# A change to a kernel

A Trainium2 kernel in Tile. Each change is traced through the code before it is run; then its result is given, and at the end why.

## The inputs

From the reference program:

~~~python
D_MODEL = 2048
BATCH = 1
SEQ = 256
DEPTH = 1
D_MIX = D_MODEL
RET_HEADS = 4
RET_DK = 256
RET_DV = 256
RET_CHUNK = 128
ROPE_BASE = 10000.0
NSA_HEADS = 8
NSA_KV_GROUPS = 2
NSA_HPG = NSA_HEADS // NSA_KV_GROUPS
NSA_DH = 128
CMP_LEN = 32
CMP_STRIDE = 16
SEL_LEN = 64
SEL_TOPK = 16
SEL_Q_BLOCK = 64
WIN = 512
WIN_Q_BLOCK = 128
N_BRANCH = 3
REL_BUCKETS = 32
REL_MAX_DIST = 128
D_FF = 5632
EPS = 1e-6
NEG = -1e30
FORCE = 1e4
RET_W = RET_HEADS * RET_DV
NSA_W = NSA_HEADS * NSA_DH
KV_W = NSA_KV_GROUPS * NSA_DH
IN_SPLITS = [RET_HEADS * RET_DK, RET_HEADS * RET_DK, RET_W, RET_W, NSA_W,
             KV_W, KV_W, KV_W, KV_W, KV_W, KV_W, NSA_HEADS * N_BRANCH]
D_IN = sum(IN_SPLITS)
kernel_name = "hymba_retnet_nsa_macaron_block"
_drawn_inputs = setup_inputs
def setup_inputs(seed: int = 0) -> dict:
    key = jax.random.key(seed)
    ks = jax.random.split(key, 24)
    f32 = jnp.float32
    def nrm(k, shape, scale):
        return jax.random.normal(k, shape, f32) * scale
    def gain(k, shape):
        return 1.0 + 0.05 * jax.random.normal(k, shape, f32)
    L, dh = CMP_LEN, NSA_DH
    return {
        "x": nrm(ks[0], (BATCH, SEQ, D_MODEL), 1.0),
        "ffn1_norm": gain(ks[1], (DEPTH, D_MODEL)),
        "ffn1_w1": nrm(ks[2], (DEPTH, D_MODEL, D_FF), D_MODEL ** -0.5),
        "ffn1_w3": nrm(ks[3], (DEPTH, D_MODEL, D_FF), D_MODEL ** -0.5),
        "ffn1_w2": nrm(ks[4], (DEPTH, D_FF, D_MODEL), D_FF ** -0.5),
        "mix_norm": gain(ks[5], (DEPTH, D_MODEL)),
        "w_in": nrm(ks[6], (DEPTH, D_MODEL, D_IN), D_MODEL ** -0.5),
        "ret_gn_gain": gain(ks[7], (DEPTH, RET_W)),
        "cmp_pe_k": nrm(ks[8], (DEPTH, L, dh), 0.1),
        "cmp_w1_k": nrm(ks[9], (DEPTH, L, dh, dh), (L * dh) ** -0.5),
        "cmp_w2_k": nrm(ks[10], (DEPTH, dh, dh), dh ** -0.5),
        "cmp_pe_v": nrm(ks[11], (DEPTH, L, dh), 0.1),
        "cmp_w1_v": nrm(ks[12], (DEPTH, L, dh, dh), (L * dh) ** -0.5),
        "cmp_w2_v": nrm(ks[13], (DEPTH, dh, dh), dh ** -0.5),
        "w_out": nrm(ks[14], (DEPTH, D_MIX, D_MODEL), D_MIX ** -0.5),
        "ffn2_norm": gain(ks[15], (DEPTH, D_MODEL)),
        "ffn2_w1": nrm(ks[16], (DEPTH, D_MODEL, D_FF), D_MODEL ** -0.5),
        "ffn2_w3": nrm(ks[17], (DEPTH, D_MODEL, D_FF), D_MODEL ** -0.5),
        "ffn2_w2": nrm(ks[18], (DEPTH, D_FF, D_MODEL), D_FF ** -0.5),
        "rel_bias": nrm(ks[19], (NSA_HEADS, REL_BUCKETS), 0.5),
        "final_norm": gain(ks[20], (D_MODEL,)),
    }
def setup_inputs(seed=0):
    import zlib
    import numpy as np
    out = dict(_drawn_inputs(seed))
    spreads = {}
    factors = {'ret_gn_gain': 3.027, 'cmp_pe_k': 31.297, 'cmp_pe_v': 3.189, 'ffn2_norm': 3.023}
    for name, (base, spread) in spreads.items():
        noise = np.random.default_rng([zlib.crc32(name.encode()), seed]).standard_normal(out[name].shape)
        drawn = base * np.exp(spread * noise) if base else spread * noise
        out[name] = __import__('jax').numpy.asarray(drawn.astype(out[name].dtype))
    for name, factor in factors.items():
        out[name] = (out[name] * factor).astype(out[name].dtype)
    return out
~~~

## The kernel

This version passes the check below.

~~~python
import numpy as np
import concourse.bass as bass
import concourse.tile as tile
from concourse import mybir
from concourse.masks import make_identity
F32 = mybir.dt.float32
F32R = mybir.dt.float32r
BF16 = mybir.dt.bfloat16
AF = mybir.ActivationFunctionType
ALU = mybir.AluOpType
AX = mybir.AxisListType
P = 128
D = 2048
S = 256
FF = 5632
KT = D // P
FB = FF // P
CH = 4
RH = 4
G = 2
HPG = 4
NCMP = 15
EPS = 1e-6
NEG = -1e30
WMAX = 1120
SCALE = 128 ** -0.5
WARM = 10
def _blocks_a(w, cols):
    n = len(cols)
    out = np.empty((n, 4, P, 4, 256), np.float32)
    for i, c in enumerate(cols):
        out[i] = w[:, c:c + 256].reshape(4, 4, P, 256).transpose(0, 2, 1, 3)
    return out.reshape(n * 4, P, 1024)
def _blocks_b(w, c0, rows=None):
    k = w.shape[0]
    return w[:, c0:c0 + 512].reshape(k // 256, 2, P, 512).transpose(0, 2, 1, 3).reshape(k // 256, P, 1024)
def _chunks(w):
    return np.concatenate([_blocks_b(w, 512 * c) for c in range(CH)])
def _layout(i):
    a = {}
    x = i["x"][0]
    a["x"] = np.ascontiguousarray(x)
    a["xt"] = np.ascontiguousarray(x.T.reshape(KT, P, S).transpose(1, 0, 2))
    for f in ("ffn1", "ffn2"):
        both = np.stack([i[f"{f}_{n}"][0].reshape(KT, P, FB, P) for n in ("w1", "w3")])
        first = both[:, :, :, :2].reshape(2, 8, 2, P, 2, P).transpose(1, 3, 2, 4, 0, 5).reshape(8, P, 1024)
        rest = both[:, :, :, 2:].reshape(2, CH, 4, P, FB - 2, P).transpose(4, 1, 3, 2, 0, 5).reshape(-1, P, 1024)
        a[f"{f}_w13"] = np.concatenate([first, rest])
        a[f"{f}_w2"] = _chunks(i[f"{f}_w2"][0])
    a["gains"] = np.ascontiguousarray(
        np.stack([i[n][0].reshape(KT, P).T for n in ("ffn1_norm", "mix_norm", "ffn2_norm")], axis=1))
    w = i["w_in"][0]
    cols = [5120, 5376, 5632, 6144] + [4096 + 256 * j for j in range(4)]
    for h in range(RH):
        cols += [256 * h, 1024 + 256 * h]
    a["win_a"] = _blocks_a(w, cols)
    vg = np.concatenate([w[:, 5888:6144], w[:, 6656:6680]], axis=1)
    a["win_vg"] = np.ascontiguousarray(vg.reshape(4, 4, P, 280).transpose(0, 2, 1, 3).reshape(4, P, 1120))
    a["win_vw"] = _blocks_a(w, [6400])
    a["win_b"] = np.concatenate([_blocks_b(w, c) for c in (2048, 2560, 3072, 3584)])
    wo = i["w_out"][0]
    a["wout"] = _chunks(np.concatenate([wo[1024:], wo[:1024]]))
    for n in "kv":
        a[f"cw1{n}"] = np.ascontiguousarray(
            i[f"cmp_w1_{n}"][0].reshape(2, 4, 4, P, P).transpose(1, 3, 2, 0, 4).reshape(4, P, 1024))
        a[f"cw2{n}"] = np.ascontiguousarray(i[f"cmp_w2_{n}"][0])
    a["pe"] = np.ascontiguousarray(np.stack([i["cmp_pe_k"][0].T, i["cmp_pe_v"][0].T], axis=1))
    a["gn"] = np.ascontiguousarray(i["ret_gn_gain"][0].reshape(8, P).T)
    a["fin"] = np.ascontiguousarray(i["final_norm"])
    a["relb"] = np.ascontiguousarray(np.tile(i["rel_bias"].T, (3, 1)))
    return a
def _bucket(n):
    n = np.maximum(n, 0)
    nf = np.maximum(n, 1).astype(np.float32)
    large = 16 + (np.log(nf / np.float32(16)) / np.float32(np.log(8.0)) * np.float32(16)).astype(np.int32)
    return np.where(n < 16, n, np.minimum(large, 31))
def _constants():
    import ml_dtypes
    c = {}
    half = 128
    inv = np.float32(10000.0) ** (-np.arange(half, dtype=np.float32) / np.float32(half))
    ang = np.arange(S, dtype=np.float32)[None, :] * inv[:, None].astype(np.float32)
    c["cs"] = np.stack([np.cos(ang), np.sin(ang)], axis=1).astype(np.float32)
    lg = np.log(1.0 - 2.0 ** (-5.0 - np.arange(RH)))
    d = np.arange(S)[None, :] - np.arange(P)[:, None]
    dec = np.where(d >= 0, np.exp(np.maximum(d, 0)[None] * lg[:, None, None]), 0.0) / 16.0
    c["dec"] = np.ascontiguousarray(dec.transpose(1, 0, 2)).astype(np.float32)
    r = np.arange(512) - 256
    oh = np.zeros((97, 512), np.float32)
    for part in range(3):
        oh[32 * part + _bucket(r), np.arange(512)] = (r >= 0)
    oh[96] = np.where(r < 0, NEG, 0.0)
    c["oh"] = np.stack([oh, oh[:, ::-1]], axis=1).astype(ml_dtypes.bfloat16)
    q = np.arange(P)[:, None]
    c["cmask"] = (q >= 16 * np.arange(16)[None, :] + 31).astype(np.float32)
    return c
class Weights:
    LOADS, SPLITS = 4, 2
    def __init__(self, nc, pool, specs):
        self.nc, self.pool, self.specs = nc, pool, specs
        self.raw, self.parts = {}, {}
        self.at = self.loaded = self.split = 0
        self.side = {}
    def pieces(self, j, n):
        return [slice(0, n // 2), slice(n // 2, n)] if j == 0 else [slice(0, n)]
    def load(self):
        ap, n = self.specs[self.loaded]
        t = self.pool.tile([P, WMAX], F32, tag="raw", bufs=self.LOADS, name="raw")
        for s in self.pieces(self.loaded, n):
            self.nc.sync.dma_start(t[:, s], ap[:, s])
        self.raw[self.loaded] = t
        self.loaded += 1
    def divide(self):
        j = self.split
        while self.loaded <= j:
            self.load()
        _, n = self.specs[j]
        raw = self.raw.pop(j)
        hi = self.pool.tile([P, WMAX], F32R, tag="hi", bufs=3, name="hi")
        lo = self.pool.tile([P, WMAX], F32R, tag="lo", bufs=3, name="lo")
        for s in self.pieces(j, n):
            self.nc.scalar.copy(hi[:, s], raw[:, s])
            self.nc.vector.tensor_tensor(lo[:, s], raw[:, s], hi[:, s].bitcast(F32), op=ALU.subtract)
        self.parts[j] = (hi, lo)
        self.split += 1
    def later(self, n, fn):
        self.side.setdefault(self.at + n, []).append(fn)
    def next(self):
        n = len(self.specs)
        while self.split < min(n, self.at + 1 + self.SPLITS):
            self.divide()
        while self.loaded < min(n, self.at + self.LOADS):
            self.load()
        for fn in self.side.pop(self.at, []):
            fn()
        got = self.parts.pop(self.at)
        self.at += 1
        return got
def program(tc, I, out):
    nc = tc.nc
    with (
        tc.tile_pool(name="keep", bufs=1) as keep,
        tc.tile_pool(name="wp", bufs=1) as wp,
        tc.tile_pool(name="st", bufs=2) as st,
        tc.tile_pool(name="ps", bufs=4, space=bass.MemoryType.PSUM) as pp,
        tc.tile_pool(name="dr", bufs=1, space=bass.MemoryType.DRAM) as dr,
    ):
        body(tc, nc, I, out, keep, wp, st, pp, dr)
def body(tc, nc, I, out, keep, wp, st, pp, dr):
    def ps(name):
        return pp.tile([P, 512], F32, tag="ps", name=name)
    def pm(name):
        return pp.tile([P, 512], F32, tag="pm", name=name)
    def tt(o, a, b, op):
        return nc.vector.tensor_tensor(o, a, b, op=op)
    specs = []
    def add(name, idx, n=1024):
        specs.append((I[name][idx], n))
    def add_pair(na, a, nb, b):
        for k in range(3):
            add(na, 4 * a + k)
        for k in range(3):
            add(nb, 4 * b + k)
        add(na, 4 * a + 3)
        add(nb, 4 * b + 3)
    def add_ffn(f):
        for t in range(FB * CH):
            add(f"{f}_w13", t)
        for t in range(CH * 22):
            add(f"{f}_w2", t)
    add_ffn("ffn1")
    add_pair("win_a", 0, "win_a", 1)
    for t in range(8, 16):
        add("win_a", t)
    for j, n in enumerate("kv"):
        for t in range(4):
            add("win_a", 16 + 4 * j + t)
            add(f"cw1{n}", t)
    for t in range(24, 32):
        add("win_a", t)
    for t in range(4):
        add("win_vg", t, 1120)
    for t in range(4):
        add("win_vw", t)
    for t in range(16):
        add("win_b", t)
    for h in range(RH):
        for t in range(8):
            add("win_a", 32 + 8 * h + t)
    for t in range(16, 32):
        add("win_b", t)
    for t in range(32):
        add("wout", t)
    add_ffn("ffn2")
    W = Weights(nc, wp, specs)
    xs = keep.tile([P, 2, D], F32, name="xs")
    ident = keep.tile([P, P], F32, name="ident")
    ones = keep.tile([P, P], F32, name="ones")
    gains = keep.tile([P, 3, KT], F32, name="gains")
    mhalf = keep.tile([P, 16], F32, name="mhalf")
    def xt_tile(x, c, name):
        x.append(keep.tile([P, 4, 2, S], F32R, tag=f"x{c}", name=f"{name}c{c}"))
    def split_x(xt, src, xg, gain, eng=nc.vector):
        eng.tensor_tensor(xg, src, gain[:, :, None].to_broadcast(list(xg.shape)), op=ALU.mult)
        nc.scalar.copy(xt[:, :, 0, :], xg)
        tt(xt[:, :, 1, :], xg, xt[:, :, 0, :].bitcast(F32), ALU.subtract)
    x1 = []
    for c in range(CH):
        xt_tile(x1, c, "x1")
    ss1 = st.tile([P, 2, CH], F32, name="ss1", bufs=1)
    def x1_pieces(j):
        return [slice(0, 1), slice(1, 2)] if j == 0 else [slice(0, 2)]
    def x1_load(landed, j, eng=nc.sync):
        for k in x1_pieces(j):
            eng.dma_start(landed[:, j, k, :], I["xt"][:, 2 * j + k.start:2 * j + k.stop, :])
    def x1_split(landed, j):
        for k in range(2):
            c, kc = divmod(2 * j + k, 4)
            raw, gain = landed[:, j, k, :], gains[:, 0, 2 * j + k:2 * j + k + 1]
            hi, lo = x1[c][:, kc, 0, :], x1[c][:, kc, 1, :]
            nc.scalar.activation(hi, raw, AF.Copy, scale=gain)
            nc.vector.scalar_tensor_tensor(lo, raw, gain, hi.bitcast(F32), op0=ALU.mult, op1=ALU.subtract)
    nc.vector.memset(ones, 1.0)
    nc.vector.memset(mhalf, -0.5)
    warm = pm("warm")
    for k in range(WARM):
        nc.tensor.matmul(warm[:, :P], ones, ones, start=True, stop=True)
    def first_loads(fp):
        landed = fp.tile([P, KT, S], F32, tag="late", name="landed").rearrange("p (j k) s -> p j k s", k=2)
        x1_load(landed, 0, nc.scalar)
        nc.scalar.dma_start(gains, I["gains"])
        W.load()
        W.load()
        x1_load(landed, 1)
        W.load()
        x1_load(landed, 2)
        W.load()
        for j in range(3, 8):
            x1_load(landed, j)
        for t in range(2):
            nc.sync.dma_start(xs[:, t, :], I["x"][t * P:(t + 1) * P, :])
        x1_split(landed, 0)
        W.divide()
        W.divide()
        x1_split(landed, 1)
        for j in range(2, 8):
            W.later(j - 2, lambda j=j: x1_split(landed, j))
        for c in range(CH):
            W.later(4 + c, lambda c=c: [sumsq(ss1, t, c) for t in range(2)])
    make_identity(nc, ident)
    def sumsq(ss, t, c):
        junk = st.tile([P, 512], F32, tag="junk", name="junk", bufs=1)
        nc.scalar.activation(junk, xs[:, t, 512 * c:512 * c + 512], AF.Square, accum_out=ss[:, t, c:c + 1])
    def rsqrt(o, v, n, mul, eng=nc.gpsimd):
        eng.tensor_scalar(o, v, mul, EPS, op0=ALU.mult, op1=ALU.add)
        nc.gpsimd.tensor_tensor(o, o, mhalf[:, :n], op=ALU.pow)
    def norm_start(ss, name):
        tot = st.tile([P, 2], F32, tag="tot", name=name + "t")
        nc.vector.tensor_reduce(tot, ss, axis=AX.X, op=ALU.add)
        rs = st.tile([P, 2], F32, tag="rs", name=name + "s")
        rsqrt(rs, tot, 2, 1.0 / D)
        dg = st.tile([P, 2, P], F32, tag="xg", name=name + "d", bufs=3)
        for t in range(2):
            nc.vector.tensor_scalar(dg[:, t, :], ident, rs[:, t:t + 1], None, op0=ALU.mult)
        return rs, dg
    def norm_row(dg, name):
        pr = ps(name + "p")
        nc.tensor.matmul(pr[:, :S], ones, dg.rearrange("p t s -> p (t s)"), start=True, stop=True)
        R = st.tile([P, S], F32, tag="R", name=name + "R", bufs=1)
        nc.vector.tensor_copy(R, pr[:, :S])
        return R
    def transpose_chunk(norm, x, c, t):
        pt = ps("pt")
        pt3 = pt.rearrange("p (j k) -> p j k", j=4)
        for j in range(4):
            nc.tensor.transpose(pt3[:, j, :], xs[:, t, 512 * c + P * j:512 * c + P * j + P], ident)
        xg = st.tile([P, 4, P], F32, tag="xg", name="xg", bufs=3)
        split_x(x[c][:, :, :, t * P:(t + 1) * P], pt3, xg, gains[:, norm, 4 * c:4 * c + 4])
    def tile_a(x, accs, c):
        hi, lo = (w[:, :1024].rearrange("p (k n) -> p k n", k=4) for w in W.next())
        for k in range(4):
            xk = x[c][:, k]
            for f, acc in enumerate(accs):
                cs = slice(f * P, (f + 1) * P)
                nc.tensor.matmul(acc, hi[:, k, cs], xk.rearrange("p j s -> p (j s)"), start=(c == 0 and k == 0),
                                 stop=False, skip_group_check=True)
                nc.tensor.matmul(acc[:, :S], lo[:, k, cs], xk[:, 0, :], start=False, stop=(c == 3 and k == 3),
                                 skip_group_check=True)
    def close_a(accs, dst):
        for f, acc in enumerate(accs):
            nc.scalar.copy(dst[:, f, :], acc[:, S:])
            tt(dst[:, f, :], acc[:, :S], dst[:, f, :], ALU.add)
    def block_a(x, dst, after=None):
        accs = pm("pa"), pm("pa")
        for c in range(CH):
            tile_a(x, accs, c)
            if after:
                after()
        close_a(accs, dst)
    def pair_a(x, da, db):
        aa, ab = [(pm("pa"), pm("pa")) for _ in range(2)]
        for accs, c in [(aa, 0), (aa, 1), (aa, 2), (ab, 0), (ab, 1), (ab, 2), (aa, 3), (ab, 3)]:
            tile_a(x, accs, c)
        close_a(aa, da)
        close_a(ab, db)
    def unit_b(lhs, ntiles, kper, width, held=1):
        acc = pm("p0"), pm("p1")
        def products(i, parts, t):
            hi, lo = (x[:, :kper * width].rearrange("p (k n) -> p k n", k=kper) for x in parts)
            for k in range(kper):
                a, b = lhs(i * kper + k, t)
                first = i == 0 and k == 0
                last = i == ntiles - 1 and k == kper - 1
                nc.tensor.matmul(acc[t][:, :width], a, hi[:, k, :], start=first, stop=False)
                nc.tensor.matmul(acc[t][:, :width], a, lo[:, k, :], start=False, stop=False)
                nc.tensor.matmul(acc[t][:, :width], b, hi[:, k, :], start=False, stop=last)
        for i in range(0, ntiles - held):
            parts = W.next()
            for t in range(2):
                products(i, parts, t)
        kept = []
        for t in range(2):
            for j in range(held):
                if t == 0:
                    kept.append(W.next())
                products(ntiles - held + j, kept[j], t)
        return acc
    def lhs_x(x):
        def f(kt, t):
            c, k = divmod(kt, 4)
            return [x[c][:, k, j, t * P:(t + 1) * P] for j in range(2)]
        return f
    def up_tile(x, kt0, accs):
        nk = 8 // len(accs)
        hi, lo = (w[:, :1024].rearrange("p (k f n) -> p k f n", k=nk, n=P) for w in W.next())
        for k in range(nk):
            kt = kt0 + k
            xk = x[kt // 4][:, kt % 4]
            for f, acc in enumerate(accs):
                nc.tensor.matmul(acc, hi[:, k, f, :], xk.rearrange("p j s -> p (j s)"), start=(kt == 0), stop=False,
                                 skip_group_check=True)
                nc.tensor.matmul(acc[:, :S], lo[:, k, f, :], xk[:, 0, :], start=False, stop=(kt == KT - 1),
                                 skip_group_check=True)
    def ffn(x, get_row, row_at, finish, final=False, first=None):
        with tc.tile_pool(name="ff", bufs=1) as fp:
            hh = fp.tile([P, FB, S], F32R, name="hh")
            hl = [fp.tile([P, FB - KT, S], F32R, name="hl")]
            got = []
            if first:
                first(fp)
            def low(b):
                return hl[0][:, b, :] if b < FB - KT else hl[1][:, b - FB + KT, :]
            def gate(b, acc):
                r = fp.tile([P, 2, S], F32, tag="r", name="r", bufs=2)
                u = fp.tile([P, 2, S], F32, tag="u", name="u", bufs=2)
                for f in range(2):
                    nc.scalar.copy(r[:, f, :], acc[f][:, S:])
                    tt(u[:, f, :], acc[f][:, :S], r[:, f, :], ALU.add)
                def end():
                    tt(u, u, got[0][:, None, :].to_broadcast([P, 2, S]), ALU.mult)
                    nc.scalar.activation(r[:, 0, :], u[:, 0, :], AF.Silu)
                    tt(u[:, 1, :], u[:, 1, :], r[:, 0, :], ALU.mult)
                    nc.scalar.copy(hh[:, b, :], u[:, 1, :])
                    if b == FB - KT:
                        hl.append(fp.tile([P, KT, S], F32R, tag="late", name="hl1"))
                    tt(low(b), u[:, 1, :], hh[:, b, :].bitcast(F32), ALU.subtract)
                if got:
                    end()
                else:
                    W.later(row_at - 7 + b, end)
            W.later(row_at, lambda: got.append(get_row()))
            accs = [pm("up") for _ in range(4)]
            for i in range(8):
                up_tile(x, 2 * i, accs)
            gate(0, accs[:2])
            gate(1, accs[2:])
            for b in range(2, FB):
                accs = pm("pu"), pm("pv")
                for c in range(CH):
                    up_tile(x, 4 * c, accs)
                gate(b, accs)
            def lhs_h(kt, t):
                return hh[:, kt, t * P:(t + 1) * P], low(kt)[:, t * P:(t + 1) * P]
            for c in range(CH):
                finish(c, unit_b(lhs_h, 22, 2, 512, 3 if final and c == CH - 1 else 1))
    rs = {}
    def first_row():
        rs[0] = norm_start(ss1, "n0")
        return norm_row(rs[0][1], "n0")
    def into(x, ss, norm, scale):
        def f(c, p):
            for t in range(2):
                xc = xs[:, t, 512 * c:512 * c + 512]
                if scale == 1.0:
                    tt(xc, xc, p[t], ALU.add)
                else:
                    nc.vector.scalar_tensor_tensor(xc, p[t], scale, xc, op0=ALU.mult, op1=ALU.add)
                sumsq(ss, t, c)
            if c == CH - 1:
                rs[norm] = norm_start(ss, f"n{norm}")
            for t in range(2):
                W.later(t + 1 + (c == CH - 1), lambda t=t: turn(c, t))
            if c < CH - 1:
                W.later(6, lambda: turned(c))
        def turn(c, t):
            if t == 0:
                xt_tile(x, c, f"x{norm + 1}")
            if c == CH - 1:
                transpose_chunk(norm, x, c, t)
                return
            T = st.tile([P, 512], F32, tag="xg", name="T", bufs=3)
            nc.vector.transpose(T, xs[:, t, 512 * c:512 * c + 512])
            to = x[c][:, :, 1, t * P:(t + 1) * P].bitcast(F32)
            for i in range(4):
                for m in range(4):
                    nc.sync.dma_start(to[32 * m:32 * m + 32, :, 32 * i:32 * i + 32],
                                      T[32 * i:32 * i + 32].rearrange("a (q m b) -> m a q b", q=4, m=4)[m])
        def turned(c):
            for k in range(4):
                hi, lo = x[c][:, k, 0, :], x[c][:, k, 1, :]
                gain = gains[:, norm, 4 * c + k:4 * c + k + 1]
                nc.scalar.activation(hi, lo.bitcast(F32), AF.Copy, scale=gain)
                nc.vector.scalar_tensor_tensor(lo, lo.bitcast(F32), gain, hi.bitcast(F32), op0=ALU.mult,
                                               op1=ALU.subtract)
        return f
    oh = keep.tile([97, 2, 512], BF16, name="oh")
    relb = keep.tile([96, 8], F32, name="relb")
    rb = keep.tile([97, 8], BF16, name="rb")
    scr1 = dr.tile([8, 384], F32, name="scr1")
    scr = dr.tile([P, 8, 384], F32, name="scr")
    def bias_rows():
        part = [keep.tile([96, 8], BF16, name=f"part{j}") for j in range(3)]
        for j in range(3):
            nc.vector.tensor_copy(part[j], relb)
            nc.vector.tensor_copy(rb[32 * j:32 * j + 32, :], part[j][32 * j:32 * j + 32, :])
            if j < 2:
                tt(relb, relb, part[j], ALU.subtract)
        nc.vector.memset(rb[96:97, :], 1.0)
        vp = ps("vp")
        nc.tensor.matmul(vp[:8, :], rb, oh[:, 1, :], start=True, stop=True)
        vrow = st.tile([8, 512], F32, tag="junk", name="vrow", bufs=1)
        nc.vector.tensor_copy(vrow[:, :384], vp[:8, :384])
        nc.gpsimd.dma_start(scr1, vrow[:, :384])
    def bias_loads():
        nc.gpsimd.dma_start(relb, I["relb"])
        nc.gpsimd.dma_start(oh, I["oh"])
    W.later(40, bias_loads)
    W.later(60, bias_rows)
    W.later(80, lambda: nc.gpsimd.dma_start(scr, bass.AP(tensor=scr1.tensor, offset=scr1.offset,
                                                         ap=[[0, P], [384, 8], [1, 384]])))
    x2, x3 = [], []
    ss2 = st.tile([P, 2, CH], F32, tag="ss", name="ss2")
    ffn(x1, first_row, 9, into(x2, ss2, 1, 0.5), first=first_loads)
    ss3 = st.tile([P, 2, CH], F32, tag="ss", name="ss3")
    with tc.tile_pool(name="mx", bufs=1) as mp:
        mixer(nc, I, keep, mp, st, scr, oh, rb, ps, W, ident, x2, rs[1][0], lambda: norm_row(rs[1][1], "n1"),
              pair_a, block_a, unit_b, lhs_x(x2), rsqrt, into(x3, ss3, 2, 1.0))
    ss4 = st.tile([P, 2, CH + 1], F32, name="ss4")
    gb = []
    def finish(c, p):
        if not gb:
            gb.append(keep.tile([P, D], F32, tag="x0", name="gb"))
            nc.sync.dma_start(gb[0], I["fin"].partition_broadcast(P))
        gain = gb[0][:, 512 * c:512 * c + 512]
        for t in range(2):
            for n, w in [(0, 512)] if c < CH - 1 else [(0, 256), (1, 256)]:
                cs = slice(512 * c + 256 * n, 512 * c + 256 * n + w)
                xc = xs[:, t, cs]
                nc.vector.scalar_tensor_tensor(xc, p[t][:, 256 * n:256 * n + w], 0.5, xc, op0=ALU.mult, op1=ALU.add)
                junk = st.tile([P, 512], F32, tag="junk", name="junk", bufs=1)
                nc.scalar.activation(junk[:, :w], xc, AF.Square, accum_out=ss4[:, t, c + n:c + n + 1])
            cs = slice(512 * c, 512 * c + 512)
            if c < CH - 1:
                tt(xs[:, t, cs], xs[:, t, cs], gain, ALU.mult)
                continue
            tot = st.tile([P, 1], F32, tag="tot", name="n4t")
            nc.vector.tensor_reduce(tot, ss4[:, t, :], axis=AX.X, op=ALU.add)
            r4 = st.tile([P, 1], F32, tag="rs", name="n4s")
            rsqrt(r4, tot, 1, 1.0 / D)
            tt(xs[:, t, cs], xs[:, t, cs], gain, ALU.mult)
            for k in range(CH):
                x = xs[:, t, 512 * k:512 * k + 512]
                if k % 2:
                    nc.scalar.activation(x, x, AF.Copy, scale=r4)
                else:
                    nc.vector.tensor_scalar(x, x, r4, None, op0=ALU.mult)
                nc.sync.dma_start(out[t * P:(t + 1) * P, 512 * k:512 * k + 512], x)
    ffn(x3, lambda: norm_row(rs[2][1], "n2"), 5, finish, True)
def mixer(nc, I, keep, mp, st, scr, oh, rb, ps, W, ident, x2, rs, get_row, pair_a, block_a, unit_b, lhs, rsqrt, finish):
    later = W.later
    def tt(o, a, b, op):
        return nc.vector.tensor_tensor(o, a, b, op=op)
    def row(r, n):
        return r[:, None, :].to_broadcast([P, n, S])
    cs = mp.tile([P, 2, S], F32, name="cs")
    dec = mp.tile([P, RH, S], F32, name="dec")
    cmask = mp.tile([P, 16], F32, name="cmask")
    pe = mp.tile([P, 2, 32], F32, name="pe")
    gn = mp.tile([P, 8], F32, name="gn")
    w2 = [mp.tile([P, P], F32, name=f"w2{n}") for n in "kv"]
    for t, n in ((pe, "pe"), (cs, "cs"), (w2[0], "cw2k"), (w2[1], "cw2v"), (cmask, "cmask"), (dec, "dec"), (gn, "gn")):
        nc.gpsimd.dma_start(t, I[n])
    bias = mp.tile([P, 8, 272], F32, name="bias")
    bias0 = mp.tile([P, 8, 16], F32, name="bias0")
    diag = bass.AP(tensor=scr.tensor, offset=scr.offset + 127, ap=[[8 * 384 - 1, P], [384, 8], [1, S]])
    nc.gpsimd.dma_start(bias[:, :, 16:], diag)
    def bias_table():
        cp = ps("cp")
        cp4 = cp[:, :256].rearrange("p (t n h) -> p t n h", t=2, n=16)
        for t in range(2):
            for n in range(NCMP):
                c0 = 225 + P * t - 16 * n
                nc.tensor.matmul(cp4[:, t, n, :], oh[:, 0, c0:c0 + P], rb, start=True, stop=True)
        for t, dst in ((0, bias0), (1, bias)):
            nc.vector.memset(dst[:, :, NCMP:16], NEG)
            nc.vector.tensor_copy(dst[:, :, :NCMP], cp4[:, t, :NCMP, :].rearrange("p n h -> p h n"))
    kcat = mp.tile([P, G, 272], F32, name="kcat")
    kw = mp.tile([P, G, S], F32, name="kw")
    vcmp = mp.tile([P, G, P], F32R, name="vcmp")
    wcmp = mp.tile([P, 2, 2, 3, 16], F32R, name="wcmp")
    nq = mp.tile([P, 8, S], F32, tag="nq", name="nq")
    v0 = [mp.tile([P, 2, 256], F32R, name=f"{n}0") for n in ("vs", "vw")]
    v1 = [mp.tile([P, 256], F32, name=f"{n}1") for n in ("vs", "vw")]
    sg = mp.tile([P, 2, 24], F32, name="sg")
    yn = [mp.tile([P, 8, S], F32R, name=n) for n in ("ynh", "ynl")]
    ptc = mp.tile([P, 2, 2, P], F32R, name="ptc")
    nc.gpsimd.memset(vcmp.bitcast(F32), 0.0)
    nc.gpsimd.memset(ptc.bitcast(F32), 0.0)
    nc.gpsimd.memset(kcat[:, :, NCMP:16], 0.0)
    got = []
    later(5, lambda: got.append(get_row()))
    later(11, bias_table)
    kv = mp.tile([P, 2, G, S], F32, tag="t4", name="kv", bufs=3)
    pair_a(x2, kv[:, 0], kv[:, 1])
    R = got[0]
    both = mp.tile([P, 2, 16, 2, 34], F32R, tag="blk", name="blk")
    bh, bl = both[:, :, :, 0], both[:, :, :, 1]
    def blocks(b):
        tt(kv[:, b], kv[:, b], row(R, 2), ALU.mult)
        for src, cols in ((kv[:, b].rearrange("p g s -> p (g s)").rearrange("p (a l) -> p l a", l=16), slice(0, 32)),
                          (pe[:, b, :].rearrange("p (j l) -> p l j", l=16), slice(32, 34))):
            nc.scalar.copy(bh[:, b, :, cols], src)
            tt(bl[:, b, :, cols], src, bh[:, b, :, cols].bitcast(F32), ALU.subtract)
    blocks(0)
    later(2, lambda: blocks(1))
    later(4, lambda: tt(cs, cs, row(R, 2), ALU.mult))
    for dst in (kcat[:, :, 16:], kw):
        block_a(x2, dst)
        tt(dst, dst, row(R, 2), ALU.mult)
    hidT = mp.tile([P, 30], F32, name="hidT")
    hid3 = mp.tile([P, G, 3, 16], F32, name="hid3")
    nc.gpsimd.memset(hid3, 0.0)
    def compress_end(b, ph):
        half = mp.tile([68, 256], F32, tag="L0", name="half", bufs=2)
        nc.vector.tensor_copy(half, ph[:68, :256])
        def turn():
            pt = ps("pht")
            for j in range(2):
                nc.tensor.transpose(pt[:, 68 * j:68 * j + 68], half[:, P * j:P * j + P], ident[:68, :68])
            z = mp.tile([P, 2, 34], F32, tag="z", name="z")
            pt4 = pt[:, :136].rearrange("p (j q a) -> p j q a", j=2, q=2)
            nc.vector.tensor_copy(z, pt4[:, :, 1])
            tt(z, z, pt4[:, :, 0], ALU.add)
            tt(z[:, 0, 32:33], z[:, 0, 32:33], z[:, 1, 33:34], ALU.add)
            a, c = (z[:, j, :32].rearrange("p (g n) -> p g n", g=G) for j in range(2))
            tt(a[:, :, :NCMP], a[:, :, :NCMP], c[:, :, 1:], ALU.add)
            bias_z = z[:, 0, 32:33]
            if b == 0:
                nc.scalar.activation(hidT.rearrange("p (g n) -> p g n", g=G), a[:, :, :NCMP], AF.Silu, bias=bias_z)
            else:
                for k in range(3):
                    nc.scalar.activation(hid3[:, :, k, :NCMP], a[:, :, :NCMP], AF.Silu, bias=bias_z)
        def second():
            po = ps("pcmp")
            if b == 0:
                nc.tensor.matmul(po[:, :30], w2[0], hidT, start=True, stop=True)
                nc.vector.tensor_copy(kcat[:, :, :NCMP], po[:, :30].rearrange("p (g n) -> p g n", g=G))
            else:
                for g in range(G):
                    nc.tensor.matmul(po[:48, g * P:(g + 1) * P], hid3[:, g].rearrange("p k n -> p (k n)"), w2[1],
                                     start=True, stop=True)
                po3 = po[:, :256].rearrange("p (g e) -> p g e", g=G)
                nc.vector.tensor_copy(vcmp[:48], po3[:48])
                tt(vcmp[32:48], po3[32:48], vcmp[32:48].bitcast(F32), ALU.subtract)
        later(1, turn)
        later(3, second)
    ph = [ps("phk"), ps("phv")]
    turns = [(b, i) for b in range(2) for i in range(4)]
    def compress():
        b, i = turns.pop(0)
        hi, lo = (x[:, :1024].rearrange("p (l n) -> p l n", l=4) for x in W.next())
        o = ph[b][:68, :256]
        for l in range(4):
            l0 = 4 * i + l
            blk = both[:, b, l0].rearrange("p q a -> p (q a)")
            nc.tensor.matmul(o, blk, hi[:, l, :], start=(l0 == 0), stop=False)
            nc.tensor.matmul(o, blk, lo[:, l, :], start=False, stop=(l0 == 15))
        if i == 3:
            compress_end(b, ph[b])
    for j in range(4):
        q = nq[:, 2 * j:2 * j + 2, :]
        block_a(x2, q, compress if j < 2 else None)
        nc.vector.scalar_tensor_tensor(q, q, SCALE, row(R, 2), op0=ALU.mult, op1=ALU.mult)
    for j, width in ((0, 280), (1, 256)):
        p = unit_b(lhs, 4, 4, width)
        for t in range(2):
            dst = v1[j] if t else v0[j][:, 0, :]
            nc.vector.tensor_scalar(dst, p[t][:, :256], rs[:, t:t + 1], None, op0=ALU.mult)
            if t == 0:
                nc.vector.scalar_tensor_tensor(v0[j][:, 1, :], p[t][:, :256], rs[:, t:t + 1], dst.bitcast(F32),
                                               op0=ALU.mult, op1=ALU.subtract)
            if j == 0:
                nc.vector.tensor_scalar(sg[:, t, :], p[t][:, 256:280], rs[:, t:t + 1], None, op0=ALU.mult)
    nc.scalar.activation(sg, sg, AF.Exp, scale=-1.0)
    nc.vector.tensor_scalar(sg, sg, 1.0, None, op0=ALU.add)
    nc.vector.reciprocal(sg, sg)
    def attend(h):
        g = h // HPG
        L0 = mp.tile([P, 272], F32, tag="L0", name="L0", bufs=2)
        L1 = mp.tile([P, 528], F32, tag="L1", name="L1", bufs=2)
        mx = mp.tile([P, 2, 3], F32, tag="mx", name="mx", bufs=2)
        sm = mp.tile([P, 2, 3], F32, tag="sm", name="sm", bufs=2)
        cuts = ((L0, (0, 16, 144, 272)), (L1, (0, 16, 272, 528)))
        def scores0():
            p = ps("s0")
            q = nq[:, h, :P]
            nc.tensor.matmul(p[:, :144], q, kcat[:, g, :144], start=True, stop=True)
            nc.tensor.matmul(p[:, 144:272], q, kw[:, g, :P], start=True, stop=True)
            tt(L0[:, :16], p[:, :16], bias0[:, h, :], ALU.add)
            tt(L0[:, 16:].rearrange("p (b k) -> p b k", b=2), p[:, 16:272].rearrange("p (b k) -> p b k", b=2),
               bias[:, h, None, 144:].to_broadcast([P, 2, P]), ALU.add)
            soft(0)
        def scores1():
            p, p2 = ps("s1"), ps("s2")
            q = nq[:, h, P:]
            nc.tensor.matmul(p[:, :272], q, kcat[:, g, :], start=True, stop=True)
            nc.tensor.matmul(p2[:, :256], q, kw[:, g, :], start=True, stop=True)
            tt(L1[:, :272], p[:, :272], bias[:, h, :], ALU.add)
            tt(L1[:, 272:], p2[:, :256], bias[:, h, 16:], ALU.add)
            soft(1)
        def soft(t):
            L, cut = cuts[t]
            nc.vector.tensor_reduce(mx[:, t, 0:1], L[:, :16], axis=AX.X, op=ALU.max, negate=True)
            nc.vector.tensor_reduce(mx[:, t, 1:3], L[:, 16:].rearrange("p (b k) -> p b k", b=2), axis=AX.X,
                                    op=ALU.max, negate=True)
            for b in range(3):
                x = L[:, cut[b]:cut[b + 1]]
                nc.scalar.activation(x, x, AF.Exp, bias=mx[:, t, b:b + 1], accum_out=sm[:, t, b:b + 1])
        def weigh():
            nc.vector.reciprocal(sm, sm)
            tt(sm, sm, sg[:, :, 3 * h:3 * h + 3], ALU.mult)
            xc = mp.tile([P, 2, 16], F32, tag="z", name="xc")
            for t in range(2):
                L, cut = cuts[t]
                for b in range(3):
                    x = L[:, cut[b]:cut[b + 1]]
                    if t == 0 and b == 0:
                        nc.vector.scalar_tensor_tensor(xc[:, 0], x, sm[:, t, b:b + 1], cmask, op0=ALU.mult,
                                                       op1=ALU.mult)
                    elif b == 0:
                        nc.vector.tensor_scalar(xc[:, 1], x, sm[:, t, b:b + 1], None, op0=ALU.mult)
                    else:
                        nc.vector.tensor_scalar(x, x, sm[:, t, b:b + 1], None, op0=ALU.mult)
            wc = wcmp[:, h % 2]
            nc.scalar.copy(wc[:, :, 0::2, :], xc[:, :, None, :].to_broadcast([P, 2, 2, 16]))
            tt(wc[:, :, 1, :], xc, wc[:, :, 0, :].bitcast(F32), ALU.subtract)
        PT0 = mp.tile([P, 2, 2, S], F32R, tag="PT0", name="PT0", bufs=2)
        PT1 = mp.tile([P, 2, P], F32, tag="PT1", name="PT1", bufs=2)
        pc = ptc[:, h % 2]
        def turn():
            a, b = ps("ta"), ps("tb")
            for j, x in enumerate((L0[:, 16:144], L1[:, 16:144], L0[:, 144:], L1[:, 272:400])):
                nc.tensor.transpose(a[:, j * P:(j + 1) * P], x, ident)
            for j, x in enumerate((L1[:, 144:272], L1[:, 400:])):
                nc.tensor.transpose(b[:, j * P:(j + 1) * P], x, ident)
            for t in range(2):
                x = wcmp[:, h % 2, t].bitcast(F32).rearrange("p k n -> p (k n)")
                nc.tensor.transpose(b[:48, (2 + t) * P:(3 + t) * P], x, ident)
            a3 = a.rearrange("p (j q) -> p j q", j=2)
            nc.scalar.copy(PT0[:, 0], a3)
            tt(PT0[:, 1], a3, PT0[:, 0].bitcast(F32), ALU.subtract)
            nc.scalar.copy(PT1, b[:, :256].rearrange("p (j q) -> p j q", j=2))
            nc.vector.tensor_copy(pc[:48], b[:48, 256:].rearrange("p (j q) -> p j q", j=2))
        def values():
            o = ps("o")[:, :S]
            d = slice(g * P, (g + 1) * P)
            def mm(v, p, q0, start=False, stop=False):
                nc.tensor.matmul(o[:, q0:], v, p, start=start, stop=stop, skip_group_check=True)
            for j in range(2):
                for q, k in ((0, 0), (0, 1), (1, 0)):
                    mm(v0[j][:, q, d], PT0[:, k, j, :], 0, start=(j == q == k == 0))
            mm(vcmp[:, g, :], pc.rearrange("p j q -> p (j q)"), 0)
            mm(v1[0][:, d], PT1[:, 0, :], P)
            mm(v1[1][:, d], PT1[:, 1, :], P, stop=True)
            nc.scalar.copy(yn[0][:, h, :], o)
            tt(yn[1][:, h, :], o, yn[0][:, h, :].bitcast(F32), ALU.subtract)
        t0 = 2 + 6 * h
        later(t0, scores0)
        later(t0 + 1, scores1)
        later(t0 + 3, weigh)
        later(t0 + 5, turn)
        later(t0 + 7, values)
    for h in range(8):
        attend(h)
    vr = mp.tile([P, 2, 1024], F32, name="vr")
    for c in range(2):
        p = unit_b(lhs, 8, 2, 512)
        for t in range(2):
            nc.scalar.activation(vr[:, t, 512 * c:512 * c + 512], p[t], AF.Copy, scale=rs[:, t:t + 1])
    y = mp.tile([P, 2048], F32, tag="blk", name="y").rearrange("p (t e) -> p t e", t=2)
    def retain(h):
        qk = mp.tile([P, 2, 2, S], F32, tag="t4", name="qk", bufs=3)
        def rotate(i):
            p = qk[:, i]
            ab = mp.tile([P, 2, 2, S], F32, tag="t4", name="ab", bufs=3)
            tt(ab[:, 0], p, row(cs[:, 0], 2), ALU.mult)
            tt(ab[:, 1], p, row(cs[:, 1], 2), ALU.mult)
            tt(qk[:, i, 0], ab[:, 0, 0], ab[:, 1, 1], ALU.subtract)
            tt(qk[:, i, 1], ab[:, 0, 1], ab[:, 1, 0], ALU.add)
        sT = mp.tile([P, 384], F32, tag="sT", name="sT", bufs=2)
        def decay():
            p = ps("sT")
            for k in range(2):
                nc.tensor.matmul(p[:, :256], qk[:, 1, k, :P], qk[:, 0, k, :], start=(k == 0), stop=(k == 1))
            for k in range(2):
                nc.tensor.matmul(p[:, 256:384], qk[:, 1, k, P:], qk[:, 0, k, P:], start=(k == 0), stop=(k == 1))
            tt(sT[:, :256], p[:, :256], dec[:, h, :], ALU.mult)
            tt(sT[:, 256:], p[:, 256:384], dec[:, h, :P], ALU.mult)
        def values():
            p = ps("yr")
            e = slice(256 * h, 256 * h + 256)
            nc.tensor.matmul(p[:, :256], sT[:, :P], vr[:, 0, e], start=True, stop=True)
            nc.tensor.matmul(p[:, 256:], sT[:, P:256], vr[:, 0, e], start=True, stop=False)
            nc.tensor.matmul(p[:, 256:], sT[:, 256:], vr[:, 1, e], start=False, stop=True)
            mv = st.tile([P, 2, 2], F32, tag="mv", name="mv")
            for t in range(2):
                bn = st.tile([P, 6], F32, tag="bn", name="bn")
                nc.vector.bn_stats(bn, p[:, 256 * t:256 * t + 256])
                nc.vector.bn_aggr(mv[:, t, :], bn)
            r = st.tile([P, 2], F32, tag="gr", name="gr")
            rsqrt(r, mv[:, :, 1], 2, 1.0)
            for t in range(2):
                nc.vector.tensor_scalar(y[:, t, e], p[:, 256 * t:256 * t + 256], mv[:, t, 0:1], r[:, t:t + 1],
                                        op0=ALU.subtract, op1=ALU.mult)
        block_a(x2, qk[:, 0])
        rotate(0)
        block_a(x2, qk[:, 1])
        later(1, lambda: rotate(1))
        later(3, decay)
        later(5, values)
    for h in range(RH):
        retain(h)
    yr = []
    def gate(c, p):
        if c == 0:
            both = mp.tile([P, 2, 4, S], F32R, tag="nq", name="yr0")
        else:
            both = keep.tile([P, 2, 4, S], F32R, tag="x3", name="yr1")
        yr.append([both[:, 0], both[:, 1]])
        for t in range(2):
            s = mp.tile([P, 512], F32, tag="L1", name="gs", bufs=2)
            nc.scalar.activation(s, p[t], AF.Silu, scale=rs[:, t:t + 1])
            yc = y[:, t, 512 * c:512 * c + 512]
            tt(yc, yc, s, ALU.mult)
    def gate_turn(c, j0):
        pt = ps("yt")
        for j in range(2):
            for t in range(2):
                e = 512 * c + P * (j0 + j)
                nc.tensor.transpose(pt[:, S * j + P * t:S * j + P * t + P], y[:, t, e:e + P], ident)
        for j in range(2):
            gain = gn[:, 4 * c + j0 + j:4 * c + j0 + j + 1]
            src = pt[:, S * j:S * j + S]
            hi, lo = (x[:, j0 + j, :] for x in yr[c])
            nc.scalar.activation(hi, src, AF.Copy, scale=gain)
            nc.vector.scalar_tensor_tensor(lo, src, gain, hi.bitcast(F32), op0=ALU.mult, op1=ALU.subtract)
    for c in range(2):
        gate(c, unit_b(lhs, 8, 2, 512))
        later(1, lambda c=c: gate_turn(c, 0))
        later(2, lambda c=c: gate_turn(c, 2))
    def lhs_y(kt, t):
        ts = slice(t * P, (t + 1) * P)
        if kt < 8:
            return yn[0][:, kt, ts], yn[1][:, kt, ts]
        c, k = divmod(kt - 8, 4)
        return yr[c][0][:, k, ts], yr[c][1][:, k, ts]
    for c in range(CH):
        finish(c, unit_b(lhs_y, 8, 2, 512))
def kernel(**inputs):
    import concourse.bacc as bacc
    from concourse.bass_utils import run_bass_kernel_spmd
    arrays = {k: np.ascontiguousarray(v) for k, v in {**_layout(inputs), **_constants()}.items()}
    nc = bacc.Bacc("TRN2", target_bir_lowering=False, num_devices=1)
    I = {k: nc.dram_tensor(f"in_{k}", v.shape, mybir.dt.from_np(v.dtype), kind="ExternalInput").ap()
         for k, v in arrays.items()}
    out = nc.dram_tensor("out_y", (S, D), F32, kind="ExternalOutput").ap()
    with tile.TileContext(nc) as tc:
        program(tc, I, out)
    r = run_bass_kernel_spmd(nc, [{f"in_{k}": v for k, v in arrays.items()}], core_ids=[0])
    return np.asarray(r.results[0]["out_y"]).reshape(1, S, D)
~~~

## The check

Each version is built for the chip and then run in the instruction-level simulator with its race detector on. The run must end, and the outputs must be finite and agree with the reference within bounds. A version can fail by a data race, a semaphore race, a deadlock, NaN or inf, wrong values, a read of memory that it has not written, or a refusal by the build. The simulator fills memory that was never written with NaN and refuses most reads of bytes that still belong to an earlier tile. Tile gives a tile its slot at its first write; tiles of one tag take their slots in the order in which the code first writes them, while other ready work may be reordered; a deadlock over slots is found when the kernel is built. The race detector takes semaphore waits and drains, with what follows from them, as order. Queue order serves between TensorE's matmuls and transposes, except in the row-tile case below; on another engine it does not order a compute instruction's write after an earlier compute instruction's read, whatever the distance. It also counts as data races, when nothing orders them, two engines on one PSUM bank and 32-partition quadrant, reads included; two matmuls from different row tiles of one tiling mode into one bank and quadrant; and two Pool instructions in which different Q7 cores both read or both write the same 16 partitions, the cores being counted from each operand's start partition. A wait on an engine's compute instruction covers its earlier compute instructions. Most reads of SBUF or PSUM bytes last written under another tensor's name are refused, padding included.

## Change 1, to the kernel above

~~~diff
--- before.py
+++ after.py
@@ -36,20 +36,27 @@
     return w[:, c0:c0 + 512].reshape(k // 256, 2, P, 512).transpose(0, 2, 1, 3).reshape(k // 256, P, 1024)
 def _chunks(w):
     return np.concatenate([_blocks_b(w, 512 * c) for c in range(CH)])
+def _turned():
+    d = np.arange(2048)
+    c, q, m, r = d // 512, d // 128 % 4, d // 32 % 4, d % 32
+    return np.where(c < 3, 512 * c + 128 * m + 32 * q + r, d)
 def _layout(i):
     a = {}
+    turned = _turned()
     x = i["x"][0]
     a["x"] = np.ascontiguousarray(x)
     a["xt"] = np.ascontiguousarray(x.T.reshape(KT, P, S).transpose(1, 0, 2))
     for f in ("ffn1", "ffn2"):
-        both = np.stack([i[f"{f}_{n}"][0].reshape(KT, P, FB, P) for n in ("w1", "w3")])
+        order = turned if f == "ffn2" else slice(None)
+        both = np.stack([i[f"{f}_{n}"][0][order].reshape(KT, P, FB, P) for n in ("w1", "w3")])
         first = both[:, :, :, :2].reshape(2, 8, 2, P, 2, P).transpose(1, 3, 2, 4, 0, 5).reshape(8, P, 1024)
         rest = both[:, :, :, 2:].reshape(2, CH, 4, P, FB - 2, P).transpose(4, 1, 3, 2, 0, 5).reshape(-1, P, 1024)
         a[f"{f}_w13"] = np.concatenate([first, rest])
         a[f"{f}_w2"] = _chunks(i[f"{f}_w2"][0])
     a["gains"] = np.ascontiguousarray(
-        np.stack([i[n][0].reshape(KT, P).T for n in ("ffn1_norm", "mix_norm", "ffn2_norm")], axis=1))
-    w = i["w_in"][0]
+        np.stack([i[n][0][o].reshape(KT, P).T for n, o in (("ffn1_norm", slice(None)), ("mix_norm", turned),
+                                                           ("ffn2_norm", turned))], axis=1))
+    w = i["w_in"][0][turned]
     cols = [5120, 5376, 5632, 6144] + [4096 + 256 * j for j in range(4)]
     for h in range(RH):
         cols += [256 * h, 1024 + 256 * h]
@@ -346,6 +353,7 @@
             hh = fp.tile([P, FB, S], F32R, name="hh")
             hl = [fp.tile([P, FB - KT, S], F32R, name="hl")]
             got = []
+            stages.append(lambda: fp.tile([P, 8, P], F32, name="stage"))
             if first:
                 first(fp)
             def low(b):
@@ -387,7 +395,9 @@
     def first_row():
         rs[0] = norm_start(ss1, "n0")
         return norm_row(rs[0][1], "n0")
+    stages = []
     def into(x, ss, norm, scale):
+        stage = {}
         def f(c, p):
             for t in range(2):
                 xc = xs[:, t, 512 * c:512 * c + 512]
@@ -401,7 +411,7 @@
             for t in range(2):
                 W.later(t + 1 + (c == CH - 1), lambda t=t: turn(c, t))
             if c < CH - 1:
-                W.later(6, lambda: turned(c))
+                W.later(10, lambda: turned(c))
         def turn(c, t):
             if t == 0:
                 xt_tile(x, c, f"x{norm + 1}")
@@ -410,18 +420,21 @@
                 return
             T = st.tile([P, 512], F32, tag="xg", name="T", bufs=3)
             nc.vector.transpose(T, xs[:, t, 512 * c:512 * c + 512])
-            to = x[c][:, :, 1, t * P:(t + 1) * P].bitcast(F32)
+            if t == 0:
+                stage[c] = stages[-1]()
             for i in range(4):
-                for m in range(4):
-                    nc.sync.dma_start(to[32 * m:32 * m + 32, :, 32 * i:32 * i + 32],
-                                      T[32 * i:32 * i + 32].rearrange("a (q m b) -> m a q b", q=4, m=4)[m])
+                W.later(3 * t + i + 1, lambda i=i: spread(c, t, T, i))
+        def spread(c, t, T, i):
+            for m in range(4):
+                nc.sync.dma_start(stage[c][32 * m:32 * m + 32, 4 * t + i, :],
+                                  T[32 * i:32 * i + 32, P * m:P * m + P])
         def turned(c):
+            raw = stage[c].rearrange("p i (k s) -> p k i s", k=4)
             for k in range(4):
-                hi, lo = x[c][:, k, 0, :], x[c][:, k, 1, :]
+                hi, lo = (x[c][:, k, j, :].rearrange("p (i s) -> p i s", i=8) for j in range(2))
                 gain = gains[:, norm, 4 * c + k:4 * c + k + 1]
-                nc.scalar.activation(hi, lo.bitcast(F32), AF.Copy, scale=gain)
-                nc.vector.scalar_tensor_tensor(lo, lo.bitcast(F32), gain, hi.bitcast(F32), op0=ALU.mult,
-                                               op1=ALU.subtract)
+                nc.scalar.activation(hi, raw[:, k], AF.Copy, scale=gain)
+                nc.vector.scalar_tensor_tensor(lo, raw[:, k], gain, hi.bitcast(F32), op0=ALU.mult, op1=ALU.subtract)
         return f
     oh = keep.tile([97, 2, 512], BF16, name="oh")
     relb = keep.tile([96, 8], F32, name="relb")
@@ -453,6 +466,7 @@
     ffn(x1, first_row, 9, into(x2, ss2, 1, 0.5), first=first_loads)
     ss3 = st.tile([P, 2, CH], F32, tag="ss", name="ss3")
     with tc.tile_pool(name="mx", bufs=1) as mp:
+        stages.append(lambda: mp.tile([P, 8, P], F32, tag="t4", name="stage", bufs=3))
         mixer(nc, I, keep, mp, st, scr, oh, rb, ps, W, ident, x2, rs[1][0], lambda: norm_row(rs[1][1], "n1"),
               pair_a, block_a, unit_b, lhs_x(x2), rsqrt, into(x3, ss3, 2, 1.0))
     ss4 = st.tile([P, 2, CH + 1], F32, name="ss4")
~~~

### Trace

1. The diff, hunk by hunk.
- `_turned` and `_layout`: permute rows of `w_in`, of ffn2's `w1`/`w3`, and of two gain rows.
- `ffn`: appends a `stage` maker, 4096 bytes in pool `ff`.
- `into`: `turned` moves from `later(6)` to `later(10)`. The 16 DMAs per `turn` are spread over four `later` calls and write `stage[c]`.
- `turned`: reads `stage[c]` instead of `lo`.
- Mixer: a maker in pool `mx` on tag `t4`, bufs=3.

2. Does the permutation match the data? The vector transpose works in 32×32 blocks, so `T[32i+a, 32B+b]` holds feature 32B+a of token 32i+b. `spread` copies `T[32 * i:32 * i + 32, P * m:P * m + P]` to partitions 32m+a, row 4t+i. Column 128m+32k+b therefore holds feature 128m+32k+a. `raw` puts it in block k, partition 32m+a, which is position 512c+128k+32m+a. `_turned` at q=k gives 512c+128m+32k+a. For d=37: q=0, m=1, r=5, result 133. On the device, m=1, a=5, k=0 gives 133. The token is 32(4t+i)+b, the flat index of "(i s)". They agree.

3. Are all consumers permuted, and only those? x2 feeds `win_a`, `win_vg`, `win_vw` and `win_b`, all cut from `w = i["w_in"][0][turned]`. x3 feeds ffn2's `w13`, indexed by `order`. Gains 1 and 2 are permuted. ffn1 keeps `slice(None)`. `wout` and `w2` contract over other data and stay. Chunk 3 still uses `transpose_chunk`, and `np.where(c < 3, …, d)` leaves it in place. `xs` itself is not reordered, so residuals and output are untouched. Values hold.

4. Do the callbacks run in the right order? Let A be `W.at` when `f(c)` is called. `turn` runs at A+1 and A+2. Spreads for t=0 land at A+1+i+1, so A+2..A+5. For t=1 they land at A+2+3+i+1, so A+6..A+9. `turned` is at A+10, after all eight rows and 32 DMAs have filled 128 partitions × 8 × 128. Every `later` offset is at least 1, so nothing is added to a list already popped. No unwritten byte of `stage` is read.

5. Does `turned(c)` precede the first read of `x[c]`? In ffn1 the units take 22 tiles, so chunk 2 finishes at A2+10, before A2+22. In the mixer a unit takes 8 tiles: `f(3)` is at A2+8, and ffn2 starts there. `up_tile` reads chunk 2 at i=4, in the tile at A2+12. `turned(2)` is at A2+10, two tiles earlier. Chunk 3 turns at A2+10 and A2+11 and is read at i=6, A2+14. The order of appends to `x` is kept too: c=0,1,2,3.

6. Slots of `xg`, bufs=3. In the mixer, T(c,0) is last read at A+5 and T(c,1) at A+9. The next chunk starts at A+8: its T(c+1,0) comes at A+9 in the third slot, and T(c+1,1) at A+10 takes T(c,0)'s. At A2+8 `dg` takes T(1,1)'s slot, last read at A1+9 = A2+1. The chunk-3 `xg` tiles at A2+10 and A2+11 take T(2,0) and T(2,1), already read by A2+5 and A2+9. No request waits for a reader written after it.

7. Slots of `stage`. In `ff` there is one slot: chunk 0 is done at A+10, chunk 1 first written at A+24. In `mx`, three `t4` slots serve three stages, after the last `ab` has been read by `rotate` and the last `qk` by `decay`, long before `wout`. The `t4` slot is 2·2·256·4 = 4096 bytes and the stage 8·128·4 = 4096.

8. Space in ffn1, in bytes. `keep`: xs 16384, ident and ones 1024, gains 192, mhalf 64, x0..x3 32768, oh 2048, relb 32, rb 32, parts 96: 52640. `wp`: 10 × 4480 = 44800. `st`: xg 6144, junk 2048, R 1024, small tiles about 544: 9760. `ff`: hh 45056, hl 28672, late 16384, r and u 8192, stage 4096: 102400. Total 209600 against about 208 KiB. It fits by about 3,200. In `mx` the tag exists already, so nothing grows.

9. Operands. The DMAs move 32 partitions × 512 contiguous bytes, SBUF to SBUF, FP32 on both sides, with no cast. The partition step is in dim 0. In `turned` both views are [P, 8, 32]; `raw` steps 128 elements, stays within the row, and starts at partition 0. ScalarE writes `hi` as F32R from F32. VectorE's two tensor inputs start in the same quadrant. All are legal.

10. Is a tile used after its pool closes? Stage 2 of the mixer comes from `mp`. The mixer returns at A2+8, yet `spread(2, 1, T, 2)` and `spread(2, 1, T, 3)` run at A2+8 and A2+9, and `turned(2)` reads at A2+10. All three are traced inside ffn2, after `mx` has closed and `ff` has opened over the same space. This is new: before, `turned(2)` ran at A2+6 and used a `keep` tile.

11. Can an `ff` tile take those bytes first? ffn2 writes its first `ff` tile, `r`, in `gate(0, …)`, after eight `up_tile` calls, so at A2+16 in code. `hh` and `hl` are written in `end`, later still. A slot is given at first write, and Tile builds releases that depend on all accessors, `turned(2)` included. `turned(2)` needs no `ff` tile (it needs stage, gains and x3's slot), so waiting for the release makes no cycle. Whether the builder refuses an access traced after a pool's exit is not printed.

12. Cross-engine order: DMA to `stage`, then ScalarE and VectorE reads, then slot reuse are all tracked accesses of Tile tiles. The added DMAs have no hand-written semaphore.

13. Weighing. The arithmetic, order, slots and space close. The riskiest new access is `turned(2)` on `raw[:, k]` from `mx` after that pool has closed. It is closed by `gate(0, accs[:2])` coming six tiles later, and by releases that depend on every accessor. The leftover risk is a builder refusal, or reuse of the closed pool's bytes. The forecast is a pass, with that doubt large.

Verdict before the run: it passes the check (chance of passing: 57 in 100).

### Result

The version passed the check. It also gave the right result on a Trainium2 chip.

## Why change 1 passed

A near version read memory that it had not written, or went out of bounds:

~~~text
RuntimeError: Attempt to read data for sbuf tensor stage_5095 (id: 739) accessed memory that's partially uninitialized
~~~

From that version to this one:

~~~diff
--- before.py
+++ after.py
@@ -412,5 +412,5 @@
                 W.later(t + 1 + (c == CH - 1), lambda t=t: turn(c, t))
             if c < CH - 1:
-                W.later(11, lambda: turned(c))
+                W.later(10, lambda: turned(c))
         def turn(c, t):
             if t == 0:
@@ -424,5 +424,5 @@
                 stage[c] = stages[-1]()
             for i in range(4):
-                W.later(4 * t + i, lambda i=i: spread(c, t, T, i))
+                W.later(3 * t + i + 1, lambda i=i: spread(c, t, T, i))
         def spread(c, t, T, i):
             for m in range(4):
~~~

The easiest place to break is the schedule of `spread`. In `next`, `for fn in self.side.pop(self.at, []):` takes the list out before any callback runs, and `self.at += 1` comes only after them. A callback that calls `later(0, …)` therefore files work under an index that has already been popped and is not popped again.

`turn` is such a callback. The line `W.later(3 * t + i + 1, lambda i=i: spread(c, t, T, i))` gives offsets 1 to 4 for t=0 and 4 to 7 for t=1, so all eight spreads run, at A+2 to A+9. `turned` follows at A+10, where A is `W.at` when `f(c)` is called.

The near version had `W.later(4 * t + i, …)`. At t=0, i=0 the offset is 0, so that `spread` is lost and row 0 of `stage[c]`, 128 of its 1024 elements per partition, is not written. Then `raw = stage[c].rearrange(…)` is read in full. The message says that a `stage` tensor is "partially uninitialized", which fits. The offset 11 in place of 10 for `turned` does not explain it: its last spread would run at A+9. The rule comes from the code of `Weights`; the message confirms its effect.

The trace in hindsight. The forecast was right. Step 4 decided it: offsets of at least 1 in this chain, "so nothing is added to a list already popped". That is exactly the near version's fault. Read over the whole kernel, step 4's "Every `later` offset is at least 1" would be too wide: in `first_loads`, `W.later(j - 2, …)` at j=2 passes 0, harmlessly, because it is called before the first `next` and index 0 has not yet been popped. The recount agrees: A+2..A+5, A+6..A+9, A+10; 209600 bytes, about 3,200 below about 212,800; `turned(2)` two tiles before the read at A2+12 and six before `gate(0, …)`.

Step 13 ranked another place as riskiest, the `mx` stage used after its pool closes. Step 11 left open whether the builder refuses that, resting partly on unprinted behaviour. The result settles it for this program: the build accepted the access and the check passed. The chip's right result was reported separately.

To carry over. When a callback run by a queue schedules more callbacks on that queue, compute the smallest offset and check whether the current index has already been popped; here an offset of 0 silently loses the write.
